# A change to a kernel

A Trainium2 kernel in raw Bass. Each change is traced through the code before it is run; then its result is given, and at the end why.

## The inputs

From the reference program:

~~~python
D_MODEL = 1024
BATCH = 1
SEQ = 256
DEPTH = 1
SSD_EXPAND = 2
D_INNER = SSD_EXPAND * D_MODEL
SSD_HEAD_DIM = 64
SSD_HEADS = D_INNER // SSD_HEAD_DIM
SSD_GROUPS = 8
SSD_STATE = 128
SSD_CONV = 5
SSD_CHUNK = 128
CONV_DIM = D_INNER + 2 * SSD_GROUPS * SSD_STATE
ATTN_HEAD_DIM = 64
ATTN_Q_HEADS = D_MODEL // ATTN_HEAD_DIM
ATTN_KV_HEADS = 4
ATTN_WIDTH = ATTN_Q_HEADS * ATTN_HEAD_DIM
KV_WIDTH = ATTN_KV_HEADS * ATTN_HEAD_DIM
WINDOW = 128
BLOCK = 128
N_BUCKETS = 32
MAX_DISTANCE = 128
D_FF = 4 * D_MODEL
EPS = 1e-6
IN_SPLITS = (D_INNER, CONV_DIM, 2 * SSD_HEADS, ATTN_WIDTH, KV_WIDTH, KV_WIDTH, 2 * D_MODEL)
N_IN = sum(IN_SPLITS)
GRID_W = 64
N_HEADS = 8
HEAD_DIM = 64
ATTN_WIDTH_2 = N_HEADS * HEAD_DIM
CONV_WIDTH = D_MODEL // 2
CONV_K = 3
WIN_ROWS_MAX = 8
WIN_COLS = 16
Q_COL_BLOCK = 16
KEY_COL_SPAN = 32
D_FF_2 = 4 * D_MODEL
NEG_INF = -1e30
PROJ_SPLITS = [ATTN_WIDTH_2, ATTN_WIDTH_2, ATTN_WIDTH_2, CONV_WIDTH, CONV_WIDTH, CONV_WIDTH, D_MODEL]
def setup_inputs(seed=0):
    out = dict(first_inputs(seed))
    for name, value in second_inputs(seed + 1).items():
        if name != "x":
            out[name + "_2"] = value
    return out
def setup_inputs(seed=0):
    import zlib
    import numpy as np
    out = dict(_drawn_inputs(seed))
    spreads = {}
    factors = {'attn_sink': 8.0,
     'norm1_g_2': 4.884,
     'q_norm_g_2': 64.0,
     'k_norm_g_2': 64.0,
     'norm2_g_2': 35.408,
     'rpb_2': 8.0}
    for name, (base, spread) in spreads.items():
        noise = np.random.default_rng([zlib.crc32(name.encode()), seed]).standard_normal(out[name].shape)
        drawn = base * np.exp(spread * noise) if base else spread * noise
        out[name] = __import__('jax').numpy.asarray(drawn.astype(out[name].dtype))
    for name, factor in factors.items():
        out[name] = (out[name] * factor).astype(out[name].dtype)
    return out
~~~

## The kernel

This version passes the check below. Parts that the changes do not touch are left out, as marked.

~~~python
import math
from contextlib import ExitStack
import concourse.bass as bass
from concourse import mybir
F32 = mybir.dt.float32
F32R = mybir.dt.float32r
I32 = mybir.dt.int32
ALU = mybir.AluOpType
ACT = mybir.ActivationFunctionType
AX_X = mybir.AxisListType.X
P = 128
TOK = 256
# ... lines 13 to 21 left out
CONV_TAPS = 5
# ... lines 23 to 34 left out
GRID_W = 64
XROW2 = TOK + 2
RAW_RING = 3
SPLIT_RING = 3
AHEAD = 2
PIECE = 2048
S_Q = 0
S_DT = 2
S_KV = 5
S_XBC = 7
S_Z = 23
S_GATE = 31
S_AO = 39
S_SO = 43
S_WO = 51
S_MI = 55
S_MO = 71
S_Q2 = 87
S_K2 = 89
S_V2 = 91
S_CB2 = 93
S_CC2 = 95
S_CH2 = 97
S_G2 = 99
S_AB2 = 107
S_CV2 = 109
S_WO2 = 111
S_MI2 = 115
S_MO2 = 131
SLOTS = 147
PARAMS = [
    ("ident", P), ("gain", 32), ("flip", P), ("tri", 4 * P), ("ssd_gain", 16), ("conv_w", 5 * 32), ("conv_b", 32),
    ("conv_w2", 12), ("qk_gain", 2), ("dt_bias", 64), ("a_log", 64), ("d_skip", 32), ("sink", 16),
    ("mask2", GRID_W), ("quad", 26),
]
PARAM_AT = {}
for _name, _width in PARAMS:
# ... lines 72 to 79 stand in the diff
    ("wo", S_WO, "acc", 4), ("mi", S_MI, "feat", 16), ("mo", S_MO, "acc", 16),
    ("q2", S_Q2, "tok", 2), ("k2", S_K2, "tok", 2), ("v2", S_V2, "tok", 2), ("cb2", S_CB2, "feat", 2),
    ("cc2", S_CC2, "feat", 2), ("ch2", S_CH2, "feat", 2), ("g2", S_G2, "tok", 8),
    ("ab2", S_AB2, "acc", 2), ("cv2", S_CV2, "acc", 2), ("wo2", S_WO2, "acc", 4),
    ("mi2", S_MI2, "feat", 16), ("mo2", S_MO2, "acc", 16),
]
def slot_table():
    table = []
    for name, first, form, count in STRETCHES:
        assert first == len(table)
        before = sum(row[0] == name for row in table)
        for i in range(count):
            if form == "acc":
                table.append((name, form, 0, i, i == 0, i == count - 1))
            elif form == "dt":
                table.append((name, form, 0, 0, True, True))
            else:
                table.append((name, form, (before + i) // 2, i % 2, i % 2 == 0, i % 2 == 1))
    assert len(table) == SLOTS
    return table
def build(nc, w_stream, w_dt, x_in, params_in, table_in, onehot_in, gate_bias_in, post_in, rpb_in,
          rel_scratch, out):
    slots = slot_table()
    ctx = ExitStack()
    with ctx:
        base = (nc.sbuf_base + 31) // 32 * 32
        def at(name, shape, offset, dt=F32):
            return nc.alloc_sbuf_tensor_at(name, shape, dt, offset=base + offset)
        raw = [at(f"raw{i}", [P, PIECE], 8192 * i) for i in range(RAW_RING)]
        w_hi = [at(f"w_hi{i}", [P, PIECE], 24576 + 8192 * i, F32R) for i in range(SPLIT_RING)]
        w_lo = [at(f"w_lo{i}", [P, PIECE], 49152 + 8192 * i, F32R) for i in range(SPLIT_RING)]
        q2_hi = at("q2_hi", [P, PIECE], 124928, F32R)
        q2_lo = at("q2_lo", [P, PIECE], 157696, F32R)
        def split_home(s):
            return (q2_hi, q2_lo) if s == S_Q2 + 1 else (w_hi[s % SPLIT_RING], w_lo[s % SPLIT_RING])
        params = at("params", [P, PARAM_COLS], 73728)
        def param(name):
            first, width = PARAM_AT[name]
            return params[:, first:first + width]
# ... lines 119 to 123 left out
        conv_w = param("conv_w").rearrange("p (t k) -> p t k", t=CONV_TAPS)
        conv_b = param("conv_b")
        conv_w2 = param("conv_w2").rearrange("p (t k) -> p t k", t=3)
        qk_gain = param("qk_gain")
        mask2 = param("mask2")
        quad = param("quad")
        top = [73728 + 4 * PARAM_COLS]
        def scratch(name, shape):
            n = 1
            for s in shape[1:]:
                n *= s
            start = (top[0] + 31) // 32 * 32
            top[0] = start + 4 * n
            return at(name, shape, start)
        a_pos = scratch("a_pos", [P, 2 * HEADS])
        dt = scratch("dt", [P, RT, 2 * HEADS])
        adt = scratch("adt", [P, RT, 2 * HEADS])
        sums = scratch("sums", [P, 4, HEADS])
        ssq = scratch("ssq", [P, 4])
        root = scratch("root", [P, 2])
        rstd = scratch("rstd", [P, 2])
        row_scale = scratch("row_scale", [P, 3, 2])
        soft = scratch("soft", [P, 2, 6, 4])
        gstat = scratch("gstat", [P, 3, RT * GROUPS])
        hstat = scratch("hstat", [P, 3, 2 * RT * HEADS2])
        y_off = scratch("y_off", [P, RT, GW])
        junk = at("junk", [P, GW], 157760)
        assert top[0] <= 83968, top[0]
        ht_hi = at("ht_hi", [P, 8, TOK], 83968, F32R)
        ht_lo = at("ht_lo", [P, 8, TOK], 92160, F32R)
        ot_hi = at("ot_hi", [P, 8, TOK], 100352, F32R)
        ot_lo = at("ot_lo", [P, 8, TOK], 108544, F32R)
        x = at("x", [P, RT, D], 100352)
        g_post = at("g_post", [P, 2, D], 108544)
        bc = at("bc", [P, 16, TOK], 116736)
# ... lines 159 to 164 stand in the diff
        dtw = at("dtw", [P, 6, RT, 2 * HEADS], 159584)
        dt_feat = at("dt_feat", [P, TOK], 162656)
        x_first = at("x_first", [P, RT, D], 116736)
        bias1 = at("bias1", [P, Q_HEADS, BIAS_W], 175968)
        q_t = at("q_t", [P, 8, TOK], 200544)
        k_t = at("k_t", [P, 2, TOK], 208736)
        v_tok = at("v_tok", [P, RT, 256], 210784)
        logit1 = [at(f"logit1_{i}", [P, 4, TOK], 116736 + 4096 * i) for i in range(2)]
        prob_t1 = [at(f"prob_t1_{i}", [P, RT, 4, P], 124928 + 4096 * i) for i in range(2)]
        onehot = at("onehot", [33, REL_W], 133120)
        table = at("table", [33, Q_HEADS], 135168)
        rel_row = at("rel_row", [Q_HEADS, REL_W], 137216)
        zg = at("zg", [P, RT, D_INNER], 175968)
        gates = at("gates", [P, RT, 2 * D], 192352)
        decay = [[at(f"decay{i}_{c}", [P, PER_GROUP, P], 141376 + 4096 * i + 2048 * c) for c in range(RT)]
                 for i in range(2)]
        decay_back = [at(f"decay_back{c}", [P, PER_GROUP, P], 149568 + 2048 * c) for c in range(RT)]
        cb = at("cb", [P, RT, P], 153664)
        far = at("far", [P, 2, P], 154688, F32R)
        ndt = at("ndt", [P, RT, 2 * HEADS], 158272)
        unit = at("unit", [P, P], 158784, F32R)
        adt_wide = at("adt_wide", [P, 4, 4, HEADS], 175968)
        ndt_wide = at("ndt_wide", [P, 4, 4, HEADS], 184160)
        cum_hi = at("cum_hi", [P, 4, P], 178016, F32R)
        cum_lo = at("cum_lo", [P, 4, P], 180064)
        cum_sign = at("cum_sign", [P, 4, P], 182112)
        cum = at("cum", [P, 4, P], 198496)
        cum_l = [at("cum_l0", [P, 2, PER_GROUP, P], 194400, F32R), at("cum_l1", [P, 2, PER_GROUP, P], 202592, F32R)]
        cum_s = [at("cum_s0", [P, 4, P], 206688, F32R), at("cum_s1", [P, 4, P], 155712, F32R)]
        state = at("state", [P, 2, GW], 208736)
        x_state = at("x_state", [P, 2, GW], 210784)
        yt_hi = at("yt_hi", [P, 16, TOK], 116736, F32R)
        yt_lo = at("yt_lo", [P, 16, TOK], 133120, F32R)
# ... lines 198 to 201 left out
        square_out = [at(f"square_out{i}", [P, 512], 206848 + 2048 * i) for i in range(2)]
        qk2 = at("qk2", [P, RT, 1024], 116736)
        v2 = at("v2", [P, RT, 512], 124928)
        qk2_t = at("qk2_t", [P, 8, TOK], 129024)
        cb2 = at("cb2", [P, 4, TOK], 137216)
        cc2 = at("cc2", [P, 4, TOK], 141312)
        acc2 = at("acc2", [P, 4, TOK], 145408)
        z2 = at("z2", [P, 4, XROW2], 149504)
        co_hi = at("co_hi", [P, 4, TOK], 153664, F32R)
        co_lo = at("co_lo", [P, 4, TOK], 157760, F32R)
        logit2 = [at(f"logit2_{i}", [P, 4, TOK], 161856 + 4096 * i) for i in range(2)]
        prob_t2 = [at(f"prob_t2_{i}", [P, RT, 4, P], 170048 + 4096 * i) for i in range(2)]
        bias2 = at("bias2", [P, RT, HEADS2, TOK], 178240)
        gates2 = at("gates2", [P, RT, 2 * D], 194624)
        o2_hi = at("o2_hi", [P, 4, TOK], 108544, F32R)
        o2_lo = at("o2_lo", [P, 4, TOK], 112640, F32R)
        scale_wide = at("scale_wide", [P, RT, P], 198656)
        scale_row = at("scale_row", [P, 2, TOK], 199680)
        ps = ctx.enter_context(nc.psum_tensor("ps", [P, 8, 512], F32))
        def sem(name):
            return ctx.enter_context(nc.semaphore(name))
        landed = [sem(f"piece_landed{i}") for i in range(RAW_RING)]
        hi_ready, lo_ready, piece_done = sem("hi_ready"), sem("lo_ready"), sem("piece_done")
        filled = [sem(f"bank_filled{b}") for b in range(8)]
        drained = [sem(f"bank_drained{b}") for b in range(8)]
        act_chain, dve_chain = sem("act_chain"), sem("dve_chain")
        x_landed = [sem(f"x_landed{r}") for r in range(RT)]
        first_params_landed, params_landed, rel_landed = (
            sem("first_params_landed"), sem("params_landed"), sem("rel_landed"))
        row_one, rel_saved, bias1_landed = sem("row_one"), sem("rel_saved"), sem("bias1_landed")
        pads_zero, a_ready = sem("pads_zero"), sem("a_ready")
        ssq_ready, meansq_ready, root_ready = sem("ssq_ready"), sem("meansq_ready"), sem("root_ready")
        hn_ready, turned_hi, x_ready = sem("hn_ready"), sem("turned_hi"), sem("x_ready")
# ... lines 235 to 244 stand in the diff
            sem("gated"), sem("gsq_ready"), sem("gmean_ready"), sem("groot_ready"), sem("y_normed"))
        gate_bias_landed, gate_bias_rest, gate_ready = (
            sem("gate_bias_landed"), sem("gate_bias_rest"), sem("gate_ready"))
        mixed_ready, post_landed = sem("mixed_ready"), sem("post_landed")
        square_ready, ff_hi_ready, ff_ready = (
            sem("square_ready"), sem("ff_hi_ready"), sem("ff_ready"))
        bias2_landed, bias2_masked = sem("bias2_landed"), sem("bias2_masked")
        hsum_ready, hmean_ready, hroot_ready, qk_normed = (
            sem("hsum_ready"), sem("hmean_ready"), sem("hroot_ready"), sem("qk_normed"))
        tap2_ready, conv2_ready, co_hi_ready, co_ready = (
            sem("tap2_ready"), sem("conv2_ready"), sem("co_hi_ready"), sem("co_ready"))
        scale_ready, wide_ready = sem("scale_ready"), sem("wide_ready")
        out_saved = sem("out_saved")
        uses, fills, where = [0] * 8, [0] * 8, {}
        def ready(eng, key):
            eng.wait_ge(*where[key][2])
        def emptied(eng, key):
            eng.wait_ge(drained[where[key][0]], where[key][1] + 1)
        def drain_of(key):
            return drained[where[key][0]], 1
        def bank(key):
            return where[key][0]
        block = ctx.enter_context(nc.Block())
        @block.tensor
        def _(pe):
            def claim(key, b):
                if uses[b]:
                    pe.wait_ge(drained[b], uses[b])
                where[key] = [b, uses[b], None]
                uses[b] += 1
            def fill_of(key):
                b = where[key][0]
                fills[b] += 1
                where[key][2] = (filled[b], fills[b])
                return filled[b], 1
            def three(o, act_hi, act_lo, hi, lo, weights_still, first, last):
                pairs = ([(hi, act_hi), (hi, act_lo), (lo, act_hi)] if weights_still
                         else [(act_hi, hi), (act_hi, lo), (act_lo, hi)])
                for n, (still, moving) in enumerate(pairs):
                    ins = pe.matmul(o, still, moving, start=first and n == 0, stop=last and n == 2,
# ... lines 285 to 293 left out
            def stream_hi_first(s):
# ... lines 295 to 306 left out
                def product(o, act, w, kt, tokens, cols, first, last):
                    k, c = 4 * part + kt, slice(kt * 512 + cols.start, kt * 512 + cols.stop)
                    a, b = act[:, k, tokens], w[:, c]
                    return pe.matmul(o, a if form == "tok" else b, b if form == "tok" else a, start=first, stop=last,
# ... lines 311 to 377 left out
            def stream(s, between=None):
# ... lines 379 to 381 left out
                if name in hi_first and chunk == 0 and form != "acc":
                    stream_hi_first(s)
                    return
                if form == "acc":
# ... lines 386 to 465 left out
            def turn_pairs(name, source, count, first=0):
                for j in range(first, first + count):
# ... lines 468 to 557 left out
            def conv_turn(c):
                pe.wait_ge(conv_silu, c + 1)
                for r in range(RT):
                    key = ("turn", c, r)
                    claim(key, 4 + r)
                    for i in range(4):
                        src = acc_of(c)[:, i, r * P:r * P + P] if c < 4 else \
                            bc[:, 4 * (c - 4) + i, r * P:r * P + P]
# ... lines 566 to 574 left out
            def ssd_diagonal(g):
                claim(("y", g), 4)
                pe.wait_ge(decay_scaled, 2 * (g + 1))
                for c in range(RT):
                    for h in range(PER_GROUP):
                        o = c * GW + h * HD
                        f = g * GW + h * HD
                        ins = pe.matmul(ps[:, 4, o:o + HD], decay[g % 2][c][:, h, :], xtok[:, c, f:f + HD],
# ... lines 583 to 611 left out
            def ssd_cb(g):
                claim(("cb", g), 7)
                for c in range(RT):
                    ins = pe.matmul(ps[:, 7, c * P:c * P + P], bc[:, g, c * P:c * P + P],
                                    bc[:, 8 + g, c * P:c * P + P], start=True, stop=True)
                ins.then_inc(*fill_of(("cb", g)))
            def ssd_across(g):
                emptied(pe, ("state", g))
                claim(("off", g), 7)
                for i in range(RT):
                    ins = pe.matmul(ps[:, 7, i * GW:i * GW + GW], bc[:, 8 + g, i * P:i * P + P],
                                    state[:, i, :], start=True, stop=True)
                ins.then_inc(*fill_of(("off", g)))
            def slot_middle(s):
                if 0 <= s - 10 < 8:
                    values1(s - 10)
                if s in TURN_AT:
                    conv_turn(TURN_AT[s])
# ... lines 630 to 637 left out
            for s in range(SLOTS):
# ... lines 639 to 668 left out
                if 0 <= s - 9 < 8:
                    prob_turn("a1", s - 9, 0, logit1)
                    prob_turn("a1", s - 9, 1, logit1)
# ... lines 672 to 688 left out
                if 0 <= s - 25 < GROUPS:
                    if s == 25:
                        pe.wait_ge(conv_silu, 8)
                    ssd_cb(s - 25)
                    ssd_decay(s - 25, 0)
                if 36 <= s < 40:
                    for j in range(2 * (s - 36), 2 * (s - 36) + 2):
                        pe.wait_ge(y_normed, j + 1)
                        turn_pairs("yt", xtok, 1, j)
# ... lines 698 to 734 left out
        def _(sp):
            for r in range(RT):
                sp.dma_start(x_first[:, r, :], x_in[r * P:r * P + P, :]).then_inc(x_landed[r], 16)
            sp.dma_start(params[:, 0:FIRST_PARAMS], params_in[:, 0:FIRST_PARAMS]).then_inc(first_params_landed, 16)
            for s in range(SLOTS):
# ... lines 740 to 746 left out
                if s == 1:
                    sp.dma_start(params[:, FIRST_PARAMS:], params_in[:, FIRST_PARAMS:]).then_inc(params_landed, 16)
# ... lines 749 to 757 left out
        def _(act):
# ... lines 759 to 784 left out
            def turned_hi_gain(name, j, dest, column):
                ready(act, (name, j))
                for i in range(2):
                    ins = act.activation(dest[:, 2 * j + i, :],
# ... lines 789 to 814 left out
            def exps(a, logit, first, sink):
                act.wait_ge(negmax_ready, first + a + 1)
# ... lines 817 to 823 left out
            def decay_exps(g, c):
                for d, dest in enumerate((decay[g % 2][c], decay_back[c])):
# ... lines 826 to 831 left out
                    act.activation(dest[:, :, :], ps[:, 5 + d, :].rearrange("p (h l) -> p h l", h=PER_GROUP),
# ... lines 833 to 845 left out
            def feed_forward(name, c):
                first = 8 * (name == "mi2") + c
                for half in range(2):
                    key = (name, c, half)
                    ready(act, key)
                    if c or name == "mi2":
                        act.wait_ge(ff_ready, 2 * first - 1 + half)
                    act.activation(ff_tmp[half][:, :], ps[:, bank(key), :], ACT.Relu).then_inc(*drain_of(key))
                for half in range(2):
                    act.wait_ge(square_ready, 2 * first + half + 1)
# ... lines 856 to 865 left out
            for s in range(SLOTS):
                late = s in (S_MI - 1, S_MI2 - 1)
                if s + AHEAD < SLOTS and s != S_Q2 - 1 and not late:
                    split_hi(s + AHEAD)
                if s == S_Q2 - 2:
                    split_hi(S_Q2 + 1)
                name, form, chunk, part, opens, closes = slots[s]
                if s == 0:
                    ready(act, "rel")
                    act.activation(rel_row[:, :], ps[0:Q_HEADS, 4, :], ACT.Copy).then_inc(*drain_of("rel"))
                if s == 1:
                    act.wait_ge(params_landed, 16)
                    act.activation(a_pos[:, :], param("a_log"), ACT.Exp).then_inc(a_ready, 1)
                if name == "q" and closes:
                    for half in range(2):
                        ready(act, ("q", chunk, half))
                        f = 4 * chunk + 2 * half
                        act.activation(q_t[:, f:f + 2, ::-1],
                                       ps[:, bank(("q", chunk, half)), :].rearrange("p (a b) -> p a b", a=2),
                                       ACT.Copy, scale=HD ** -0.5).then_inc(*drain_of(("q", chunk, half)))
                if name == "kv" and closes:
                    for half, dest in enumerate((k_t, v_tok)):
                        ready(act, ("kv", 0, half))
                        act.activation(dest[:, :, :],
                                       ps[:, bank(("kv", 0, half)), :].rearrange("p (a b) -> p a b", a=2),
                                       ACT.Copy).then_inc(*drain_of(("kv", 0, half)))
                if s == S_DT + 1:
                    act.wait_ge(dt_neg, 1)
                    act.activation(dtw[:, 2], dtw[:, 1], ACT.Exp).then_inc(dt_exp, 1)
                if 0 <= s - 10 < 8:
                    values_hi(s - 10)
                if s in TURN_AT:
                    c = TURN_AT[s]
                    ready(act, ("turn", c, 0))
                    if c == 0:
                        act.wait_ge(ndt_ready, 1)
# ... lines 902 to 913 stand in the diff
                                   ACT.Exp).then_inc(*drain_of("sums"))
                if 0 <= s - 8 < 8:
                    exps(s - 8, logit1, 0, True)
                if name == "xbc" and closes:
                    c = chunk
# ... lines 919 to 924 stand in the diff
                        ready(act, ("turn", c - 4, 1))
                    for half in range(2):
                        key = ("xbc", c, half)
                        ready(act, key)
                        act.activation(conv_in[k][:, 2 * half:2 * half + 2, PAD:PAD + TOK],
                                       ps[:, bank(key), :].rearrange("p (a b) -> p a b", a=2),
                                       ACT.Copy).then_inc(*drain_of(key))
                    for i in range(4):
                        if i % 2 == 0:
                            emptied(act, ("xbc", c, i // 2))
                        f = 4 * c + i
                        act.activation(acc_of(c)[:, i, :], conv_in[k][:, i, PAD:PAD + TOK], ACT.Identity,
                                       scale=conv_w[:, 2, f:f + 1], bias=conv_b[:, f:f + 1]).then_inc(conv_tap0, 1)
                if 0 <= s - 9 < 8:
                    prob_out("a1", s - 9, 0, prob_t1)
                    prob_out("a1", s - 9, 1, prob_t1)
                if s == 18:
                    ready(act, "cum")
                    act.activation(cum_hi[:, :, :], ps[:, 6, :].rearrange("p (u l) -> p u l", u=4),
                                   ACT.Copy).then_inc(cum_hi_ready, 1)
                if 0 <= s - 28 < GROUPS:
                    g = s - 28
                    act.wait_ge(gated, g + 1)
                    for c in range(RT):
                        if g or c:
                            act.wait_ge(gsq_ready, 2 * g + c)
                        act.activation(junk[:, :], xtok[:, c, g * GW:g * GW + GW], ACT.Square,
                                       accum_out=gstat[:, 0, 2 * g + c:2 * g + c + 1]).then_inc(gsq_ready, 1)
                if 0 <= s - 26 < GROUPS:
                    g = s - 26
                    key = ("cb", g)
                    ready(act, key)
                    if g:
                        act.wait_ge(decay_scaled, 2 * g)
                    act.activation(cb[:, :, :], ps[:, 7, 0:2 * P].rearrange("p (c l) -> p c l", c=2),
                                   ACT.Copy).then_inc(*drain_of(key))
                    decay_exps(g, 0)
# ... lines 962 to 967 left out
                if name == "z" and closes:
                    for r in range(RT):
                        key = ("z", chunk, r)
                        ready(act, key)
                        act.activation(zg[:, r, chunk * 512:chunk * 512 + 512], ps[:, bank(key), :],
                                       ACT.Silu).then_inc(*drain_of(key))
# ... lines 974 to 1074 left out
        def _(dve):
# ... lines 1076 to 1085 left out
            def mean(size, out, sums_in):
                return dve.tensor_scalar(out, sums_in, 1.0 / size, EPS, ALU.mult, ALU.add)
# ... lines 1088 to 1124 left out
            def post_norm(name, which, r):
                row = slice(r, r + 1)
                for n in range(2):
# ... lines 1128 to 1130 left out
                    if n:
                        link(dve.tensor_tensor(ssq[:, row], ssq[:, row], ssq[:, 2 + r:3 + r], ALU.add))
# ... lines 1133 to 1142 left out
                for n in range(4):
                    cols = slice(n * 256, n * 256 + 256)
                    emptied(dve, (name, n // 2, r))
                    dve.scalar_tensor_tensor(x[:, r, cols], hn[:, r, cols], rstd[:, row],
                                             x[:, r, cols], ALU.mult, ALU.add).then_inc(x_ready, 1)
# ... lines 1148 to 1159 left out
            def add_residual(name):
                for r in range(RT):
                    for n in range(2):
                        cols = slice(n * 512, n * 512 + 512)
                        ready(dve, (name, n, r))
                        if name == "mo2":
                            ins = dve.scalar_tensor_tensor(x[:, r, cols], ps[:, 2 * n + r, :],
                                                           row_scale[:, 1, r:r + 1], x[:, r, cols],
                                                           ALU.mult, ALU.add)
                        else:
                            ins = dve.tensor_tensor(x[:, r, cols], ps[:, 2 * n + r, :], x[:, r, cols], ALU.add)
                        ins.then_inc(*drain_of((name, n, r)))
            def softmax_sink(a):
# ... lines 1173 to 1178 left out
                for e in range(2):
                    key = ("a1s", a, e)
                    ready(dve, key)
                    for h in range(2):
                        i, head = 2 * e + h, 8 * (u // 2) + 2 * (u % 2) + 4 * e + h
                        ins = dve.tensor_tensor_reduce(logit1[k][:, i, :], ps[:, 4 + e, h * TOK:h * TOK + TOK],
                                                       bias1[:, head, at0:at0 + TOK], 1.0,
                                                       sink[:, 4 * u + i:4 * u + i + 1], ALU.add, ALU.max,
# ... lines 1187 to 1190 left out
                dve.tensor_tensor(soft[:, k, 2, :], soft[:, k, 1, :], sink[:, 4 * u:4 * u + 4],
                                  ALU.add).then_inc(negmax_ready, 1)
            def softmax_max(name, a, logit, bias):
# ... lines 1194 to 1196 left out
                for half in range(2):
                    key = (name + "s", a, half)
                    ready(dve, key)
                    dve.scalar_tensor_tensor(logit[k][:, 2 * half:2 * half + 2, :],
                                             ps[:, 4 + half, :].rearrange("p (h j) -> p h j", h=2),
                                             HD ** -0.5, bias(half), ALU.mult,
                                             ALU.add).then_inc(*drain_of(key))
# ... lines 1204 to 1213 left out
            def softmax_divide(a, logit, first, sink):
                k = a % 2
                dve.wait_ge(exp_ready, first + a + 1)
                if sink:
                    link(dve.tensor_tensor(soft[:, k, 3, :], soft[:, k, 3, :], soft[:, k, 4, :], ALU.add))
                ins = dve.reciprocal(soft[:, k, 5, :], soft[:, k, 3, :])
                if sink:
                    ins.then_inc(inverse_ready, 1)
                    return
                link(ins)
                for h in range(4):
                    ins = dve.tensor_scalar(logit[k][:, h, :], logit[k][:, h, :], soft[:, k, 5, h:h + 1],
                                            None, ALU.mult)
                ins.then_inc(prob_ready, 1)
            def softplus():
                dve.wait_ge(dt_exp, 1)
                t, e, z, w, p = dtw[:, 0], dtw[:, 2], dtw[:, 3], dtw[:, 4], dtw[:, 5]
                link(dve.tensor_scalar(w, e, 2.0, None, ALU.add))
# ... lines 1232 to 1235 left out
                for k in range(LOG1P_TERMS - 1, 0, -1):
                    link(dve.scalar_tensor_tensor(p, p, 1.0 / (2 * k + 1), w, ALU.add, ALU.mult))
                link(dve.scalar_tensor_tensor(p, p, 1.0, z, ALU.add, ALU.mult))
                link(dve.tensor_scalar(t, t, 0.0, None, ALU.max))
                link(dve.scalar_tensor_tensor(dt[:, :, :], p, 2.0, t, ALU.mult, ALU.add))
# ... lines 1241 to 1245 left out
            def minus_log_dt():
                bits = dt[:, :, :].bitcast(I32)
                e, f, m, z, w, p = (dtw[:, i] for i in range(6))
                link(dve.tensor_scalar(e.bitcast(I32), bits, 23, None, ALU.logical_shift_right))
                link(dve.tensor_scalar(m.bitcast(I32), bits, 0x007FFFFF, 0x3F800000, ALU.bitwise_and,
                                       ALU.bitwise_or))
                link(dve.tensor_copy(f, e.bitcast(I32)))
                link(dve.tensor_scalar(f, f, 127.0, -math.log(2.0), ALU.subtract, ALU.mult))
                link(dve.tensor_scalar(w, m, 1.0, None, ALU.add))
                link(dve.reciprocal(z, w))
                link(dve.scalar_tensor_tensor(z, m, 1.0, z, ALU.subtract, ALU.mult))
                link(dve.tensor_tensor(w, z, z, ALU.mult))
                link(dve.tensor_scalar(p, w, 1.0 / (2 * LOG1P_TERMS + 1), None, ALU.mult))
                for k in range(LOG1P_TERMS - 1, 0, -1):
                    link(dve.scalar_tensor_tensor(p, p, 1.0 / (2 * k + 1), w, ALU.add, ALU.mult))
                link(dve.scalar_tensor_tensor(p, p, 1.0, z, ALU.add, ALU.mult))
                dve.scalar_tensor_tensor(ndt[:, :, :], p, -2.0, f, ALU.mult, ALU.add).then_inc(ndt_ready, 1)
            def conv_taps(c, tiles):
                k = c % 2
                done = {}
                for n, tap in enumerate((0, 1, 3, 4)):
                    for i in tiles:
                        f = 4 * c + i
                        if n == 0:
                            dve.wait_ge(conv_tap0, 4 * c + i + 1)
                        else:
                            dve.wait_ge(dve_chain, done[i])
                        ins = dve.scalar_tensor_tensor(acc_of(c)[:, i, :], conv_in[k][:, i, tap:tap + TOK],
                                                       conv_w[:, tap, f:f + 1], acc_of(c)[:, i, :],
                                                       ALU.mult, ALU.add)
                        if n < 3:
                            chain[0] += 1
                            done[i] = chain[0]
# ... lines 1279 to 1284 stand in the diff
                emptied(dve, ("decay", g, c, 0)), emptied(dve, ("decay", g, c, 1))
                w = decay[g % 2][c]
                link(dve.tensor_tensor(w[:, :, :], w[:, :, :], decay_back[c][:, :, :], ALU.add))
                if c == 0:
                    emptied(dve, ("cb", g))
                dve.tensor_tensor(w[:, :, :], w[:, :, :],
                                  cb[:, c, :].unsqueeze(1).to_broadcast([P, PER_GROUP, P]),
                                  ALU.mult).then_inc(decay_scaled, 1)
            def ssd_gate(g):
                cols = slice(g * GW, g * GW + GW)
                ready(dve, ("y", g))
                dve.wait_ge(x_state_ready, 2 * (g + 1))
                for c in range(RT):
                    v = xtok[:, c, cols].rearrange("p (h d) -> p h d", h=PER_GROUP)
                    ins = dve.tensor_tensor(v, v, per_head(param("d_skip")[:, 4 * g:4 * g + 4], 4), ALU.mult)
                link(ins)
                ready(dve, ("off", g))
                for i in range(RT):
                    ins = dve.tensor_tensor(y_off[:, i].rearrange("p (h d) -> p h d", h=PER_GROUP),
                                            ps[:, 7, i * GW:i * GW + GW].rearrange("p (h d) -> p h d", h=PER_GROUP),
                                            per_head(sums[:, i, 4 * g:4 * g + 4], 4), ALU.mult)
                ins.then_inc(*drain_of(("off", g)))
                dve.tensor_tensor(xtok[:, :, cols], ps[:, 4, :].rearrange("p (c f) -> p c f", c=2),
                                  xtok[:, :, cols], ALU.add).then_inc(*drain_of(("y", g)))
                emptied(dve, ("off", g))
                emptied(dve, ("y", g))
                link(dve.tensor_tensor(xtok[:, :, cols], xtok[:, :, cols], y_off[:, :, :], ALU.add))
                if g % 2 == 0:
                    emptied(dve, ("z", g // 2, 0)), emptied(dve, ("z", g // 2, 1))
                dve.tensor_tensor(xtok[:, :, cols], xtok[:, :, cols], zg[:, :, cols],
                                  ALU.mult).then_inc(gated, 1)
            def decay_tables():
                dve.wait_ge(cum_hi_ready, 1)
                dve.tensor_tensor(cum_lo[:, :, :], ps[:, 6, :].rearrange("p (u l) -> p u l", u=4),
# ... lines 1319 to 1321 left out
                link(dve.scalar_tensor_tensor(cum[:, :, :], cum_lo[:, :, :], quad[:, 1:2], cum_sign[:, :, :],
                                              ALU.mult, ALU.add))
                for c in range(RT):
                    for j in range(PER_GROUP):
                        ins = dve.tensor_scalar(cum_l[c][:, :, j, :], cum[:, 2 * c:2 * c + 2, :],
                                                quad[:, 2 + j:3 + j], quad[:, 6 + j:7 + j], ALU.mult, ALU.add)
                ins.then_inc(tables_ready, 1)
            def feed_forward(name, c):
                first = 8 * (name == "mi2") + c
# ... lines 1331 to 1334 left out
                for half in range(2):
                    dve.wait_ge(ff_hi_ready, 2 * first + half + 1)
# ... lines 1337 to 1339 left out
            def mix(j, dest, first, second):
                for r in range(RT):
                    for n in range(2):
                        a = dest[:, r, n * 512:n * 512 + 512]
                        b = dest[:, r, D + n * 512:D + n * 512 + 512]
                        key = (second, n, r)
                        ready(dve, key)
                        own, other = (a, b) if j == 0 else (b, a)
                        dve.tensor_tensor(own, ps[:, 2 * n + r, :], own, ALU.mult).then_inc(*drain_of(key))
                        emptied(dve, key)
                        emptied(dve, (first, n, r))
                        dve.tensor_tensor(a, a, b, ALU.add).then_inc(mixed_ready, 1)
            def gate_first(name, dest, half):
                for n in range(2):
                    for r in range(RT):
                        ready(dve, (name, n, r))
                        v = dest[:, r, half * D + n * 512:half * D + n * 512 + 512]
                        dve.tensor_tensor(v, ps[:, 2 * n + r, :], v, ALU.mult).then_inc(*drain_of((name, n, r)))
            norm_first(x_first)
            split_lo(0)
            dve.wait_ge(first_params_landed, 16)
            for j in range(4):
                turned_lo_gain("norm0", j, ht_hi, ht_lo, lambda f: gain[:, 0, f:f + 1])
            split_lo(1)
            for s in range(SLOTS):
                if 0 <= s - 10 < 8:
                    values_lo(s - 10)
                if s in TURN_AT:
                    c = TURN_AT[s]
                    ready(dve, ("turn", c, 1))
                    dest = xtok[:, 1, c * 512:c * 512 + 512] if c < 4 else \
                        btok[:, 1, (c - 4) * 512:(c - 4) * 512 + 512]
                    dve.tensor_copy(dest, ps[:, 5, :]).then_inc(*drain_of(("turn", c, 1)))
                late = s in (S_WO - 1, S_MI - 1, S_WO2 - 1, S_MI2 - 1)
                if s + AHEAD < SLOTS and s != S_Q2 - 1 and not late:
                    split_lo(s + AHEAD)
                if s == S_Q2 - 2:
                    split_lo(S_Q2 + 1)
# ... lines 1378 to 1383 stand in the diff
                if s == S_DT + 1:
                    ready(dve, "dt_turn")
                    for r in range(RT):
                        ins = dve.tensor_tensor(dtw[:, 0, r], ps[:, 6, r * 64:r * 64 + 64],
                                                param("dt_bias"), ALU.add)
                    ins.then_inc(*drain_of("dt_turn"))
                    emptied(dve, "dt_turn")
                    dve.scalar_tensor_tensor(dtw[:, 1], dtw[:, 0], -1.0, dtw[:, 0], ALU.mult,
                                             ALU.min).then_inc(dt_neg, 1)
                if s == S_DT + 2:
                    softplus()
                if s == S_DT + 4:
# ... lines 1396 to 1407 stand in the diff
                        ins = dve.tensor_tensor(sums[:, 2 + i, :], sums[:, 2 + i, :],
                                                dt[:, 1 - i, (1 - i) * HEADS:(1 - i) * HEADS + HEADS], ALU.mult)
                    ins.then_inc(state_scaled, 1)
                if s == 16:
                    dve.tensor_copy(adt_wide[:, :, :, :], adt[:, :, :].rearrange("p c (d h) -> p (c d) h", d=2)
                                    .unsqueeze(2).to_broadcast([P, 4, 4, HEADS]))
                    dve.memset(ndt_wide[:, :, 0:2, :], 0.0)
                    dve.tensor_copy(ndt_wide[:, :, 2:4, :], ndt[:, :, :].rearrange("p c (d h) -> p (c d) h", d=2)
                                    .unsqueeze(2).to_broadcast([P, 4, 2, HEADS])).then_inc(adt_wide_ready, 1)
                if s == 18:
                    decay_tables()
                if 0 <= s - 26 < GROUPS:
                    ssd_weigh(s - 26, 0)
                if 0 <= s - 27 < GROUPS:
                    ssd_gate(s - 27)
                if 0 <= s - 26 < GROUPS:
                    ssd_weigh(s - 26, 1)
                if name == "gate" and closes:
                    if chunk == 0:
                        dve.wait_ge(gate_bias_landed, 32)
                    if chunk == 1:
                        dve.wait_ge(gate_bias_rest, 32)
                    for r in range(RT):
                        key = ("gate", chunk, r)
                        ready(dve, key)
                        v = gates[:, r, chunk * 512:chunk * 512 + 512]
                        dve.tensor_tensor(v, ps[:, bank(key), :], v, ALU.add).then_inc(*drain_of(key))
                if s == 35:
                    dve.wait_ge(gsq_ready, 16)
                    mean(GW, gstat[:, 1, :], gstat[:, 0, :]).then_inc(gmean_ready, 1)
                    dve.wait_ge(groot_ready, 1)
                    link(dve.reciprocal(gstat[:, 1, :], gstat[:, 2, :]))
                    for g in range(GROUPS):
                        for c in range(RT):
                            v = xtok[:, c, g * GW:g * GW + GW]
# ... lines 1443 to 1478 left out
                if name in ("cb2", "cc2") and closes:
                    dest, power = (cb2, 0) if name == "cb2" else (cc2, 1)
                    for half in range(2):
                        key = (name, 0, half)
                        ready(dve, key)
                        dve.tensor_tensor(dest[:, 2 * half:2 * half + 2, :],
# ... lines 1485 to 1487 left out
                if name in ("q2", "k2") and closes:
                    part_of = 0 if name == "q2" else 1
                    for r in range(RT):
                        emptied(dve, (name, 0, r))
                        o = (2 * part_of + r) * HEADS2
                        dve.tensor_reduce(hstat[:, 0, o:o + HEADS2],
                                          ff_tmp[0][:, :].rearrange("p (h d) -> p h d", h=HEADS2), AX_X,
                                          ALU.add).then_inc(hsum_ready, 1)
# ... lines 1496 to 1521 left out
                if 0 <= s - 95 < 4:
                    softmax_divide(s - 95, logit2, 8, False)
# ... lines 1524 to 1533 left out
                if s == S_CH2 + 3:
                    for i in range(4):
                        dve.wait_ge(tap2_ready, i + 1)
                        for tap in (0, 2):
                            link(dve.scalar_tensor_tensor(acc2[:, i, :], z2[:, i, tap:tap + TOK],
                                                          conv_w2[:, tap, i:i + 1], acc2[:, i, :],
                                                          ALU.mult, ALU.add))
# ... lines 1541 to 1565 left out
        def _(pool):
            chain = [0]
            def link(ins):
                chain[0] += 1
                ins.then_inc(pool_chain, 1)
                pool.wait_ge(pool_chain, chain[0])
# ... lines 1572 to 1585 left out
            def state_inputs(g):
                if g:
                    ready(pool, ("state", g - 1))
                for i in range(RT):
                    pool.tensor_tensor(x_state[:, i, :].rearrange("p (h d) -> p h d", h=4),
                                       xtok[:, 1 - i, g * GW:g * GW + GW].rearrange("p (h d) -> p h d", h=4),
                                       sums[:, 2 + i, 4 * g:4 * g + 4].unsqueeze(2).to_broadcast([P, 4, HD]),
                                       ALU.mult).then_inc(x_state_ready, 1)
            def decay_rows(g):
                if g >= 2:
                    ready(pool, ("decay", g - 2, 1, 0))
                pool.tensor_scalar(cum_s[g % 2][:, :, :], cum[:, :, :], quad[:, 10 + g:11 + g],
                                   quad[:, 18 + g:19 + g], ALU.mult, ALU.add).then_inc(cum_s_ready, 1)
            def softmax_times(a):
                pool.wait_ge(inverse_ready, a + 1)
                k = a % 2
                pool.tensor_tensor(logit1[k][:, :, :], logit1[k][:, :, :],
# ... lines 1603 to 1612 left out
            pool.wait_ge(conv_silu, 8)
# ... lines 1614 to 1651 left out
            for r in range(RT):
                v = bias2[:, r, :, :].rearrange("p h (a b) -> p (h a) b", b=GRID_W)
                pool.tensor_tensor(v, v, mask2.unsqueeze(1).to_broadcast([P, 4 * HEADS2, GRID_W]),
                                   ALU.add).then_inc(bias2_masked, 1)
def packed(inputs):
    import numpy as np
    def pieces_tok(w, first, count):
        for c in range(count):
            v = w[:, first + 512 * c:first + 512 * c + 512].reshape(2, 4, P, 512).transpose(0, 2, 1, 3)
# ... lines 1661 to 1689 left out
    first = np.clip(col - 8, 0, GRID_W - 16)[:, None]
    cols = np.arange(GRID_W)[None, :]
    par = {
# ... lines 1693 to 1695 left out
        "conv_w": f["conv_w"].reshape(CONV_TAPS, 32, P).transpose(2, 0, 1).reshape(P, -1),
# ... lines 1697 to 1701 left out
        "mask2": np.where((cols >= first) & (cols < first + 16), 0.0, NEG),
# ... lines 1703 to 1709 left out
    params = np.concatenate([np.asarray(par[n], np.float32).reshape(P, w) for n, w in PARAMS], 1)
# ... lines 1711 to 1717 left out
    return {
        "w_stream": stream, "w_dt": w_dt, "x_in": f["x"][0], "params": params,
# ... lines 1720 to 1736 left out
~~~

## The check

Each version is built for the chip and then run in the instruction-level simulator with its race detector on. The run must end, and the outputs must be finite and agree with the reference within bounds. A version can fail by a data race, a semaphore race, a deadlock, NaN or inf, wrong values, a read of memory that it has not written, or a refusal by the build. The simulator fills memory that was never written with NaN and refuses most reads of bytes that still belong to an earlier tile.

## Change 1, to the kernel above

~~~diff
--- before.py
+++ after.py
@@ -72,8 +72,8 @@
     PARAM_AT[_name] = (sum(w for n, w in PARAMS[:len(PARAM_AT)]), _width)
 PARAM_COLS = sum(w for _, w in PARAMS)
 FIRST_PARAMS = P + 32
-TURN_AT = {14: 0, 15: 1, 18: 2, 19: 3, 20: 4, 22: 5}
-SILU_AT = {13: (0, 1), 17: (2, 3), 19: (4,), 21: (5,), 23: (6,), 25: (7,)}
+TURN_AT = {13: 0, 15: 1, 17: 2, 19: 3, 21: 4, 23: 5}
+SLOPE_AT = {11 + 2 * c: c for c in range(8)}
 STRETCHES = [
     ("q", S_Q, "feat", 2), ("dt", S_DT, "dt", 1), ("q", S_DT + 1, "feat", 2), ("kv", S_KV, "kv", 2), ("xbc", S_XBC, "feat", 16),
     ("z", S_Z, "tok", 8), ("gate", S_GATE, "tok", 8), ("ao", S_AO, "acc", 4), ("so", S_SO, "acc", 8),
@@ -159,6 +159,9 @@
         btok = at("btok", [P, RT, 1024], 133120)
         conv_in = [at(f"conv_in{i}", [P, 4, XROW], 141376 + 8256 * i) for i in range(2)]
         conv_acc = [at(f"conv_acc{i}", [P, 4, TOK], home) for i, home in enumerate((145536, 153792, 133120, 137216))]
+        def slope_of(c):
+            return bc[:, 4 * (c - 4):4 * (c - 4) + 4, :].rearrange("p (r i) l -> p r (i l)", r=2) if c > 3 \
+                else xtok[:, :, 1536:2048]
         def acc_of(c):
             return conv_acc[c if c < 4 else c % 2]
         xtok = at("xtok", [P, RT, D_INNER], 159584)
@@ -235,10 +238,11 @@
         dt_neg, dt_exp, adt_ready, state_scaled = sem("dt_neg"), sem("dt_exp"), sem("adt_ready"), sem("state_scaled")
         negmax_ready, exp_ready, prob_ready, ot_hi_ready = (
             sem("negmax_ready"), sem("exp_ready"), sem("prob_ready"), sem("ot_hi_ready"))
-        conv_tap0, conv_tapped, conv_silu = sem("conv_tap0"), sem("conv_tapped"), sem("conv_silu")
+        conv_tap0, conv_tapped, conv_slope, conv_silu = (
+            sem("conv_tap0"), sem("conv_tapped"), sem("conv_slope"), sem("conv_silu"))
         inverse_ready, ndt_ready = sem("inverse_ready"), sem("ndt_ready")
         decay_scaled, far_ready, x_state_ready = sem("decay_scaled"), sem("far_ready"), sem("x_state_ready")
-        pool_chain = sem("pool_chain")
+        pool_chain, conv_halved = sem("pool_chain"), sem("conv_halved")
         adt_wide_ready, cum_hi_ready, tables_ready, cum_s_ready = (
             sem("adt_wide_ready"), sem("cum_hi_ready"), sem("tables_ready"), sem("cum_s_ready"))
         gated, gsq_ready, gmean_ready, groot_ready, y_normed = (
@@ -902,12 +906,15 @@
                     dest = xtok[:, 0, c * 512:c * 512 + 512] if c < 4 else \
                         btok[:, 0, (c - 4) * 512:(c - 4) * 512 + 512]
                     act.activation(dest, ps[:, 4, :], ACT.Copy).then_inc(*drain_of(("turn", c, 0)))
-                for c in SILU_AT.get(s, ()):
+                if s in SLOPE_AT:
+                    c = SLOPE_AT[s]
                     act.wait_ge(conv_tapped, 4 * (c + 1))
+                    if c:
+                        act.wait_ge(conv_silu, c)
                     if c == 4:
                         ready(act, ("a1o", 7))
-                    dest = acc_of(c)[:, :, :] if c < 4 else bc[:, 4 * (c - 4):4 * (c - 4) + 4, :]
-                    act.activation(dest, acc_of(c)[:, :, :], ACT.Silu).then_inc(conv_silu, 1)
+                    act.activation(slope_of(c), acc_of(c)[:, :, :].rearrange("p (r i) l -> p r (i l)", r=2),
+                                   ACT.Tanh).then_inc(conv_slope, 1)
                 if s == 9:
                     ready(act, "sums")
                     act.activation(sums[:, :, :], ps[:, 7, 0:4 * HEADS].rearrange("p (a b) -> p a b", a=4),
@@ -919,6 +926,7 @@
                     k = c % 2
                     if c == 0:
                         act.wait_ge(pads_zero, 1)
+                        act.wait_ge(conv_halved, 1)
                     if c >= 2:
                         act.wait_ge(conv_tapped, 4 * (c - 1))
                     if c in (4, 5):
@@ -1279,6 +1287,11 @@
                             ins.then_inc(dve_chain, 1)
                         else:
                             ins.then_inc(conv_tapped, 1)
+            def conv_active(c):
+                dve.wait_ge(conv_slope, c + 1)
+                acc = acc_of(c)[:, :, :].rearrange("p (r i) l -> p r (i l)", r=2)
+                dve.scalar_tensor_tensor(acc if c < 4 else slope_of(c), slope_of(c), 1.0, acc, ALU.add,
+                                         ALU.mult).then_inc(conv_silu, 1)
             def per_head(values, count):
                 return values.unsqueeze(2).to_broadcast([P, count, HD])
             def ssd_weigh(g, c):
@@ -1378,6 +1391,9 @@
                 name, form, chunk, part, opens, closes = slots[s]
                 if s == 0:
                     dve.wait_ge(params_landed, 16)
+                    first = PARAM_AT["conv_w"][0]
+                    taps = params[:, first:first + 6 * 32]
+                    dve.tensor_scalar(taps, taps, 0.5, None, ALU.mult).then_inc(conv_halved, 1)
                 if s == S_DT:
                     ready(dve, "dt")
                     dve.tensor_copy(dt_feat[0:64, :], ps[0:64, bank("dt"), 0:TOK]).then_inc(*drain_of("dt"))
@@ -1396,12 +1412,14 @@
                     minus_log_dt()
                 if 0 <= s - 7 < 8:
                     softmax_sink(s - 7)
+                if 0 <= s - 8 < 8:
+                    softmax_divide(s - 8, logit1, 0, True)
                 if s >= 9 and (s - 9) % 2 == 0 and (s - 9) // 2 < 8:
                     conv_taps((s - 9) // 2, (0, 1))
                 if s >= 10 and (s - 10) % 2 == 0 and (s - 10) // 2 < 8:
                     conv_taps((s - 10) // 2, (2, 3))
-                if 0 <= s - 8 < 8:
-                    softmax_divide(s - 8, logit1, 0, True)
+                if s in SLOPE_AT:
+                    conv_active(SLOPE_AT[s])
                 if s == 10:
                     emptied(dve, "sums")
                     for i in range(2):
~~~

### Trace

1. Hunks in order.
 - `TURN_AT` becomes {13:0, 15:1, 17:2, 19:3, 21:4, 23:5}. `SILU_AT` gives way to `SLOPE_AT` = {11:0, 13:1, …, 25:7}.
 - `slope_of(c)` is new: `xtok[:, :, 1536:2048]` for c<4, four rows of `bc` otherwise.
 - Semaphores `conv_slope` and `conv_halved` are added.
 - ACT: Silu is replaced by Tanh into `slope_of(c)`, with a wait on `conv_silu` ≥ c. A wait on `conv_halved` is added for chunk 0.
 - DVE: `conv_active(c)` is new and increments `conv_silu`. At s=0 DVE halves `conv_w` and `conv_b` in place. `softmax_divide` moves ahead of `conv_taps`.

2. Arithmetic. `taps` takes 6*32 columns from the start of `conv_w`. `PARAMS` lists conv_w (5*32) and then conv_b (32), so exactly those two are halved. The accumulator then holds u = v/2, and (tanh(u)+1)*u = v·sigmoid(v), which is Silu. The values agree.

3. Is the halving ordered with its readers? DVE waits `params_landed` ≥ 16 before it, and ACT waits `conv_halved` ≥ 1 at chunk 0, before tap 0 reads `conv_w[:, 2, …]` and `conv_b`. DVE's own taps first wait `conv_tap0`, which ACT raises after that wait. The Vector page of the Trainium skill warns that same-engine program order does not make a read after write safe; here the path through ACT supplies the semaphore.

4. Shapes. `acc_of(c)` is [P,4,256], rearranged to [P,2,512]. The xtok slice is [P,2,512], and four bc rows rearrange to the same. All operands of `conv_active` are SBUF fp32 with equal shapes, and its in-place output matches its input element for element. Nothing illegal appears.

5. The xtok scratch. `xtok` starts at 159584, so row 0 of the slice is bytes 165728–167776 and row 1 is 173920–175968. `dtw` ends at 162656, `dt_feat` at 163680, and `bias1` starts at 175968, so these are clear of it. Lines 198 to 201 are left out and are not judged. Reuse between chunks: Tanh of chunk c waits `conv_silu` ≥ c, so `conv_active(c-1)` has finished. Turn 3, at s=19, writes the same columns as real data; PE waits `conv_silu` ≥ 4 before the transposes, and the bank evacuations follow those, so all four slopes are consumed by then.

6. The bc scratch. Chunk 4 writes bytes 116736–120832, formerly `logit1_0`. `ready(act, ("a1o", 7))` precedes it, as it preceded the old Silu. The last attention product is the consumer, so that closes for chunks 4 to 7 in ACT order.

7. Could the new waits form a cycle? For c=0, the taps finish at DVE s=10, Tanh runs at ACT s=11, `conv_active` at DVE s=11, and the turn at s=13. For c=4 the slots are 18, 19, 19, 21. For c=7 they are 24, 25, 25, and PE's wait on `conv_silu` ≥ 8 stands at s=25. At s=11 Tanh waits for `conv_tapped` ≥ 4, which DVE's taps at s=10 already reach, so `softmax_divide(3)` at DVE s=11 does not hold Tanh back. No cycle shows.

8. Does one engine alone raise `conv_silu`? Yes, DVE now does, once per chunk and in order. `conv_slope` is raised by ACT only. No ambiguous count.

9. Reuse of the accumulators. `acc_of` returns `conv_acc[c if c < 4 else c % 2]`, so chunks 0, 4 and 6 share `conv_acc[0]`, bytes 145536–149632, and chunks 1, 5 and 7 share `conv_acc[1]`. Chunk 4 writes tap 0 at s=16 behind `if c in (4, 5): ready(act, ("turn", c - 4, 1))`, which covers both PE's reading of chunk 0 and `conv_active(0)`. Chunk 5 is covered likewise.

10. Chunk 6 closes at s=20. What precedes ACT's Identity write into `conv_acc[0]`? The lines give `act.wait_ge(conv_tapped, 4 * (c - 1))`, that is 20, then `ready(act, key)` for xbc 6 and its drain. The count 20 is reached by `conv_taps(4, (2, 3))` at DVE s=18. The last reader of chunk 4's data is `conv_active(4)` at DVE s=19, which raises `conv_silu` to 5. Formerly the last reader was ACT's own Silu at s=19, ahead of the write on the same engine. That reader has moved to DVE and no wait came with it.

11. Does another path order the two? ACT's latest wait on `conv_silu` is at s=19: c=4, value 4. The next, value 5, is in the chunk 5 Tanh at s=21, after the write. The turn of chunk 4, where PE waits `conv_silu` ≥ 5, is at s=21 as well; the turn at s=19 needs only 4. The fill of xbc 6 closes with slot 20. DVE's share of piece 20 is `split_lo(s + AHEAD)` at s=18, and even piece 21's is issued at s=19 before `conv_active(4)`. The bodies of the split helpers and parts of PE's stream are left out, but no printed wait brings `conv_silu` ≥ 5 to ACT by s=20.

12. On the machine, DVE at s=19 does `conv_taps(5, (0, 1))` and then `conv_active(4)`, which reads `conv_acc[0]` after Tanh. ACT, done with that Tanh, proceeds to s=20 and may overwrite the rows with chunk 6's tap 0. These are a DVE read and an ACT write of the same bytes with nothing between them.

13. Chunk 7 repeats it on `conv_acc[1]`. ACT at s=22 waits `conv_tapped` ≥ 24, while `conv_active(5)` reads at DVE s=21 and makes `conv_silu` 6. ACT's last such wait was for 5.

14. The moved `softmax_divide`: it waits `exp_ready`, raised from ACT's `exps(s-8)`, whose maximum came from DVE at s-1. Moving it ahead of the taps takes away no wait of its own.

15. Weighing. Arithmetic, operand forms and slot order hold. The unordered pair on `conv_acc[0]`, chunk 6's tap 0 against `conv_active(4)`, comes first; chunk 7's follows. If the timing bites, chunk 4's activation would also be wrong, but the race detector should object to the pair first. Forecast: a data race.

Verdict before the run: it fails with a data race (chance of passing: 8 in 100).

### Result

The version failed with a data race.

~~~text
RaceCondition: Single-core race (core 0)
READ(conv_acc0_84) without proper synchronization with prior op WRITE(conv_acc0_84) which is Activation instruction #157, but this READ is only synchronized with Activation instructions through #153.
Prior Instruction I-6981 : ACT Activation wait:S[bank_drained0]>=6 out=[dt.float32@conv_acc0_84_set:[[1024, 128], [1, 256]]] in=[dt.float32@conv_in0_82_set+2:[[1040, 128], [1, 256]], dt.float32@params_60_set+1000:[[1288, 128], [1, 1]], dt.float32@params_60_set+904:[[1288, 128], [1, 1]], 0] func=ActivationFunctionType.Identity  update:S[conv_tap0]++1
Current Instruction I-8467 : DVE TensorScalarPtr wait:S[conv_slope]>=5 out=[dt.float32@bc_80_set:[[4096, 128], [1, 1024]]] in=[dt.float32@bc_80_set:[[4096, 128], [1, 1024]], 1, dt.float32@conv_acc0_84_set:[[1024, 128], [1, 1024]]] op0=AluOpType.add reverse0=False op1=AluOpType.mult reverse1=False apply_transpose=False is_tensor_scalar_addr=False is_scalar_tensor_tensor=True is_tensor_tensor_scan=False negate_second_output=False  update:S[conv_silu]++1
~~~

## Trying a fix

Steps 10 to 13 hold. The write is ACT's `Identity`: `params` offsets 904 and 1000 give f = 24, chunk 6 tile 0; the read is `conv_active(4)`, `conv_slope` ≥ 5. Chunks 6 and 7 need `conv_silu` ≥ c - 1 before tap 0, a count that releases `conv_acc[c % 2]`.

~~~diff
--- before.py
+++ after.py
@@ -932,4 +932,6 @@
                     if c in (4, 5):
                         ready(act, ("turn", c - 4, 1))
+                    if c >= 6:
+                        act.wait_ge(conv_silu, c - 1)
                     for half in range(2):
                         key = ("xbc", c, half)
~~~

ACT now waits for `conv_silu` 5 at s=20 and 6 at s=22. DVE raises these at s=19 and s=21 from Tanhs that ACT has already issued, so no cycle appears in the printed code. No semaphore, count or space is added. Chunks 4 and 5 stay covered by their turns. The remaining risk is a fault hidden so far, likely an unseen user of the `xtok` scratch or a left-out wait in the last chunks. Chance of passing: 88 in 100.

The patched version passed the check.

The run confirms that the printed wait removes the reported race; the patched version was not run on a chip. The patch cures the fault and keeps the Tanh change. It orders slightly more than it must: the wait stands ahead of the copies of banks into `conv_in[k]`, which the old reader of `conv_acc` does not touch, so by the printed code it could stand just before the tap loop. That placement was not run. The wait for chunk 7 was not tested alone.

## Why change 1 failed

A buffer may be overwritten only when its last reader is ordered before the write, for example by a wait that counts that reader or by a chain of waits through other engines. Here the wait on `conv_tapped` counts only the taps, an earlier use, and nothing else orders `conv_active(4)` before the write. Before the change the last reader of chunk 4's rows was ACT's own Silu, ahead of tap 0, with ACT's wait in `emptied(act, ("xbc", c, i // 2))` on its own later copies between the two. On a chip the overwrite could give `conv_active(4)` chunk 6's tap 0.

The trace in hindsight. Steps 10 to 12 decided it. The message names the ACT write as the prior operation, so DVE's read can come too late. Step 13's pair on `conv_acc[1]` is not named by the message; it is likely real by the same count, and the patched version closes it too. Step 11 left the split helpers and parts of PE's stream open; the message settles that none of them orders the chunk 6 pair. The run of the patched version supports steps 2 to 8 in the simulator.

To carry over. When the last reader of a reused buffer moves to another engine, recheck every later overwrite: a wait that counts an earlier producer, such as `conv_tapped`, does not cover the moved reader.
